# A change to a kernel

A Trainium2 kernel in Tile. Each change is traced through the code before it is run; then its result is given, and at the end why.

## The inputs

From the reference program:

~~~python
D_MODEL = 1024
BATCH = 1
SEQ = 1024
DEPTH = 1
DEC_BATCH = 8
DEC_SEQ = 8
PAST_LEN = 8192
PAGE_SIZE = 128
MIX_WIDTH = D_MODEL
W_A = MIX_WIDTH // 4
W_B = MIX_WIDTH // 4
W_C = MIX_WIDTH // 4
W_D = MIX_WIDTH - W_A - W_B - W_C
CONV_W = 4
RG_HEADS = 4
RG_HD = W_A // RG_HEADS
RG_C = 8.0
SSD_HEAD_DIM = 64
SSD_HEADS = W_B // SSD_HEAD_DIM
SSD_GROUPS = 2
SSD_STATE = 64
SSD_CHUNK = 64
SSD_BC = SSD_GROUPS * SSD_STATE
SSD_CONV_CH = W_B + 2 * SSD_BC
GDN_HEAD_DIM = 64
GDN_HEADS = W_C // GDN_HEAD_DIM
GDN_CHUNK = 64
GDN_CONV_CH = 3 * W_C
S5_GROUP = 16
S5_GROUPS = W_D // S5_GROUP
S5_STATE = 64
ALPHA = (2.0 * DEPTH) ** 0.25
BETA_OUT = (8.0 * DEPTH) ** -0.25
IN_SPLITS = (W_A, W_A,
             SSD_CONV_CH, SSD_HEADS, W_B,
             GDN_CONV_CH, GDN_HEADS, GDN_HEADS, W_C,
             W_D, W_D)
IN_COLS = sum(IN_SPLITS)
kernel_name = "hybrid_rglru_ssd_gdn_s5_step"
F32 = jnp.float32
_first_inputs = setup_inputs
_narrow_inputs = setup_inputs
~~~

The reference program's inputs, by name, type and shape:

~~~text
x_prompt: float32 [1, 1024, 1024]
x_sample: float32 [8, 8, 1024]
cache_rglru_conv: float32 [1, 8, 3, 256]
state_rglru: float32 [1, 8, 256]
cache_ssd_conv: float32 [1, 8, 3, 512]
state_ssd: float32 [1, 8, 4, 64, 64]
cache_gdn_conv: float32 [1, 8, 3, 768]
state_gdn: float32 [1, 8, 4, 64, 64]
state_s5_re: float32 [1, 8, 16, 64]
state_s5_im: float32 [1, 8, 16, 64]
w_in: float32 [1, 1024, 2828]
w_out: float32 [1, 1024, 1024]
ln_g: float32 [1, 1024]
ln_b: float32 [1, 1024]
rg_conv_w: float32 [1, 4, 256]
rg_conv_b: float32 [1, 256]
rg_gate_a_w: float32 [1, 4, 64, 64]
rg_gate_a_b: float32 [1, 256]
rg_gate_x_w: float32 [1, 4, 64, 64]
rg_gate_x_b: float32 [1, 256]
rg_lambda: float32 [1, 256]
ssd_conv_w: float32 [1, 4, 512]
ssd_conv_b: float32 [1, 512]
ssd_dt_bias: float32 [1, 4]
ssd_a_log: float32 [1, 4]
ssd_d: float32 [1, 4]
ssd_norm_w: float32 [1, 256]
gdn_conv_w: float32 [1, 4, 768]
gdn_conv_b: float32 [1, 768]
gdn_dt_bias: float32 [1, 4]
gdn_a_log: float32 [1, 4]
gdn_norm_w: float32 [1, 64]
s5_lambda_re: float32 [1, 16, 64]
s5_lambda_im: float32 [1, 16, 64]
s5_log_dt: float32 [1, 16]
s5_b_re: float32 [1, 16, 64, 16]
s5_b_im: float32 [1, 16, 64, 16]
s5_c_re: float32 [1, 16, 16, 64]
s5_c_im: float32 [1, 16, 16, 64]
s5_d: float32 [1, 256]
s5_glu_w: float32 [1, 256, 256]
s5_glu_b: float32 [1, 256]
~~~

## The kernel

This version passes the check below. Parts that the changes do not touch are left out, as marked.

~~~python
import math
from contextlib import ExitStack
import concourse.bass as bass
import concourse.tile as tile
from concourse import mybir
from concourse._compat import with_exitstack
F32 = mybir.dt.float32
F32R = mybir.dt.float32r
F16 = mybir.dt.float16
BF = mybir.dt.bfloat16
I32 = mybir.dt.int32
AF = mybir.ActivationFunctionType
OP = mybir.AluOpType
# ... lines 14 to 16 left out
P = 128
NP = 1024
NS = 64
T = NP + NS
CL = NP + 88
SW = CL + 3
NB = 8
ALPHA = 2.0 ** 0.25
BLOCKS = ((0, 320), (320, 704), (704, 1088))
C_AX, C_AG, C_XBC, C_DT, C_BG, C_QKV, C_BD, C_CG, C_DU, C_DG = (
    0, 256, 512, 1024, 1028, 1284, 2052, 2060, 2316, 2572)
def seqs(ap):
    return ap.rearrange("p (b e) -> p b e", e=11)
def toks(ap):
    return ap.rearrange("p (b e) -> p b e", e=8)
@with_exitstack
def hybrid_step(ctx, tc, I, O, dbg=None):
    nc = tc.nc
    mm = nc.tensor.matmul
    tr = nc.tensor.transpose
    act = nc.scalar.activation
    V = nc.vector
    G = nc.gpsimd
    tt, ts, stt = V.tensor_tensor, V.tensor_scalar, V.scalar_tensor_tensor
    I = {k: v[0] if k not in ("x_prompt", "x_sample") else v for k, v in I.items()}
    con = ctx.enter_context(tc.tile_pool(name="con", bufs=1))
    xp = ctx.enter_context(tc.tile_pool(name="xp", bufs=1))
    wp = ctx.enter_context(tc.tile_pool(name="wp", bufs=3))
    sm = ctx.enter_context(tc.tile_pool(name="sm", bufs=8))
# ... lines 46 to 51 stand in the diff
    uid = [0]
    def nm(s):
        uid[0] += 1
        return f"{s}_{uid[0]}"
# ... lines 56 to 61 stand in the diff
        return bp.tile([P, 256], dt, name=nm(name), tag="t")
    def tmp2(name="u", dt=F32):
        return bp.tile([P, 512], dt, name=nm(name), tag="u", bufs=1)
    def small(shape, dt=F32, name="m"):
        n = 4 * math.prod(shape[1:])
        return sm.tile(shape, dt, name=nm(name), tag="m%d" % n, bufs={144: 5, 72: 1, 64: 4, 48: 2}.get(n, 8))
    def bank(name="p", tag="b"):
        return pm.tile([P, 512], F32, name=nm(name), tag=tag)
    def run(g):
        for _ in g:
            pass
    def merge(*streams):
        live = [[g, 0.0, w] for g, w in streams]
        while live:
            e = min(live, key=lambda e: e[1] / e[2])
            try:
                c = next(e[0])
                e[1] += c
                yield c
            except StopIteration:
                live.remove(e)
    def dump(name, ap):
        if dbg is not None and name in dbg:
# ... lines 85 to 87 left out
    def row(a):
        return a.rearrange("(o d) -> o d", o=1)
    xs2 = I["x_sample"].rearrange("b j d -> (b j) d")
    xp2 = I["x_prompt"][0]
    def load_x(i, x):
        n = NS if i == 0 else P
        nc.sync.dma_start(x[:n, :1024], xs2 if i == 0 else xp2[P * (i - 1):P * i])
        return x, n
    w_in = I["w_in"].rearrange("(k p) e -> p k e", p=P)
    def load_w(parts, kn=4, pool=None):
# ... lines 98 to 102 left out
        for k0 in range(0, 8, kn):
            wr = wp.tile([P, 536], F32, name=nm("wr"), tag="wr", bufs=2)
# ... lines 105 to 110 left out
                hv_, lv = (wp.tile([P, 536], F32R, name=nm(t), tag=t)[:, :kn * n].rearrange("p (k n) -> p k n", k=kn) for t in ("wh", "wl"))
# ... lines 112 to 119 left out
    G.iota(it, pattern=[[1, P]], base=0, channel_multiplier=-1)
# ... lines 121 to 123 left out
    ts(idf, it, 0, None, op0=OP.is_equal)
    xh = xp.tile([P, 8, T], F32R, name="xh", tag="xh")
    xl = xp.tile([P, 8, T], F32R, name="xl", tag="xl")
    for i in range(9):
        x, n = load_x(i, strip(cs, name="x"))
        c0 = 0 if i == 0 else NS + P * (i - 1)
        for q in range(2):
            px = bank("px")
            pv = px.rearrange("p (k t) -> p k t", k=4)
            for k in range(4):
                kk = 4 * q + k
# ... lines 135 to 141 stand in the diff
    idb = const([P, P], BF, "idb")
    V.tensor_copy(idb, idf)
# ... lines 144 to 157 stand in the diff
    ts(negp, tri, -1.0, 1e30, op0=OP.add, op1=OP.mult)
    ts(negs, tris[:NS, :NS], -1.0, 1e30, op0=OP.add, op1=OP.mult)
# ... lines 160 to 162 left out
    for l in range(6):
# ... lines 164 to 166 left out
        nb = P // (2 * m)
        G.affine_select(v, v, pattern=[[-2 * m, nb], [0, m]], compare_op=OP.is_ge, fill=0.0, base=-m, channel_multiplier=1)
        G.affine_select(v, v, pattern=[[2 * m, nb], [0, m]], compare_op=OP.is_ge, fill=0.0, base=2 * m - 1, channel_multiplier=-1)
# ... lines 170 to 179 left out
    mexp = const([P, 4], F32, "mexp")
# ... lines 181 to 185 left out
    at = [0]
# ... lines 187 to 190 left out
    for key, k in (("gdn_conv_w", 6), ("ssd_conv_w", 4)):
        add_rows(key, I[key].rearrange("j (t c) -> (j t) c", c=P), 4 * k)
    for key, k in (("gdn_conv_b", 6), ("ssd_conv_b", 4), ("rg_gate_a_b", 2), ("rg_gate_x_b", 2), ("s5_glu_b", 2)):
        add_rows(key, I[key].rearrange("(t c) -> t c", c=P), k)
    rows["gdn_norm_w"] = at[0]
    for hh in range(2):
# ... lines 197 to 200 left out
    for key in ("rg_conv_b", "rg_lambda", "ssd_norm_w"):
# ... lines 202 to 208 left out
    def col(key, i):
        return pcol[:, rows[key] + i:rows[key] + i + 1]
    hv = const([P, 20], F32, "hv")
    for i, key in enumerate(("ssd_dt_bias", "gdn_dt_bias", "ssd_a_log", "gdn_a_log", "ssd_d")):
        G.dma_start(hv[:, 4 * i:4 * i + 4], row(I[key]).to_broadcast([P, 4]))
    nega = const([P, 8], F32, "nega")
# ... lines 215 to 232 left out
        ps = pg.tile([P, 512], F32, name=nm("pg"), tag="g")
# ... lines 234 to 239 left out
    def gemm_ch(c0, evac):
        w = load_w([(c0, c0 + P)])
        for a, b in BLOCKS:
            gemm_block(w, a, b, evac)
            yield 3.7
    flip = [0]
    def copy_out(dst, src):
        flip[0] ^= 1
        if flip[0]:
            act(dst, src, AF.Copy)
        else:
            V.tensor_copy(dst, src)
# ... lines 252 to 255 left out
        def evac(a, b, o):
            if a == 0:
                copy_out(seqs(s[:, 1027:SW])[:, :, 3:11], toks(o[:, :NS]))
                copy_out(s[:, 3:3 + b - NS], o[:, NS:])
            else:
                copy_out(s[:, 3 + a - NS:3 + b - NS], o)
# ... lines 262 to 278 left out
    def new_tails():
        return tmp("tails")[:, :162].rearrange("p (t e) -> p t e", e=27)
    def store_tails(gt, nt, oi):
        t = 0
        while t < nt:
            n = min(4, nt - t)
            pt = bank("pt")
            for j in range(n):
                tr(pt[:27, j * P:(j + 1) * P], gt[:, t + j], idf)
            o = tmp2("tl")
            copy_out(o[:27, :n * P], pt[:27, :n * P])
            nc.sync.dma_start(O[oi][0, 0, :, t * P:(t + n) * P], o[0:3, :n * P])
            nc.sync.dma_start(O[oi + 8][0].rearrange("b r c -> (b r) c")[:, t * P:(t + n) * P], o[3:27, :n * P])
            t += n
# ... lines 293 to 298 left out
        act(u, ab, AF.Exp, scale=-1.0)
        ts(nx, x, 0.0, None, op0=OP.max)
        ts(ab, u, 2.0, None, op0=OP.add)
# ... lines 302 to 313 left out
        xc = small([P, n], name="xc")
# ... lines 315 to 342 left out
    raw = const([P, 9, 12], F32, "raw")
# ... lines 344 to 348 left out
            ps = pg.tile([P, 512], F32, name=nm("pg"), tag="g")
# ... lines 350 to 360 left out
    def decays(x, bias, na):
        xb = small([P, 9, 4], name="xb")
        tt(xb, x, bias.rearrange("p (o h) -> p o h", o=1).to_broadcast([P, 9, 4]), OP.add)
        d = softplus(xb.rearrange("p a b -> p (a b)"), 36)
        dt = const([P, 9, 4], F32, "dt")
        V.tensor_copy(dt.rearrange("p a b -> p (a b)"), d)
        da = small([P, 9, 4], name="da")
        tt(da, dt, na.rearrange("p (o h) -> p o h", o=1).to_broadcast([P, 9, 4]), OP.mult)
        daf = da.rearrange("p a b -> p (a b)")
        ps = bank("ac")
        mm(ps[:, 4:36], tri, daf[:, 4:36], start=True, stop=True)
        mm(ps[:, 0:4], tris, daf[:, 0:4], start=True, stop=True)
        mm(ps[:, 44:76], ones, daf[:, 4:36], start=True, stop=True)
        mm(ps[:, 40:44], seqm, daf[:, 0:4], start=True, stop=True)
        ac = const([P, 9, 4], F32, "ac")
        acf = ac.rearrange("p a b -> p (a b)")
        V.tensor_copy(acf, ps[:, 0:36])
        nac = const([P, 9, 4], F32, "nac")
        nacf = nac.rearrange("p a b -> p (a b)")
        ts(nacf, acf, -1.0, None, op0=OP.mult)
        ea = const([P, 9, 4], F32, "ea")
        act(ea, ac, AF.Exp)
        el = const([P, 9, 4], F32, "el")
        act(el.rearrange("p a b -> p (a b)"), ps[:, 40:76], AF.Exp)
        ed = const([P, 9, 4], F32, "ed")
        tt(ed.rearrange("p a b -> p (a b)"), ps[:, 40:76], nacf, OP.add)
        act(ed, ed, AF.Exp)
        return dt, ac, nac, ea, el, ed
    def chunk_cols(ti):
        return (0, NS) if ti == 0 else (NS + P * (ti - 1), P)
# ... lines 391 to 394 left out
    def s5(dp):
        def dk(name):
            return dp.tile([P, 512], F32, name=nm(name), tag="k", bufs=4)
        def dt_(name):
            return dp.tile([P, 512], F32, name=nm(name), tag="w", bufs=4)
# ... lines 400 to 410 left out
        for j, key in enumerate(("s5_lambda_re", "s5_lambda_im")):
            a = tmp("s5r")
            nc.scalar.dma_start(a[:8, :P], I[key].rearrange("(q g) n -> q (g n)", g=2))
            tr(pk[:, 8 * j:8 * j + 8], a[:8, :P], idf[:8, :8])
        a = tmp("s5r")
# ... lines 416 to 422 stand in the diff
        pwr = bk[:, 256:384].rearrange("p (r q s) -> p r q s", r=2, q=8)
        pwa = bk[:, 384:512].rearrange("p (r q s) -> p r q s", r=2, q=8)
        bl = dk("bl")
        br = [bl[:, j * P:(j + 1) * P].rearrange("p (q j) -> p q j", j=16) for j in range(2)]
        for j, key in enumerate(("s5_b_re", "s5_b_im")):
            nc.scalar.dma_start(br[j], I[key].rearrange("(q g) n j -> (g n) q j", g=2))
        lr, li = lam[:, 0:8], lam[:, 8:16]
        dt = small([P, 8], name="dt")
        exp_fine(dt, lam[:, 16:24], 8)
        lrd = small([P, 8], name="lrd")
# ... lines 433 to 441 stand in the diff
        k = small([P, 8], name="k")
        ts(k, ang, 1.0 / (2 * math.pi), magic, op0=OP.mult, op1=OP.add)
        ts(k, k, -magic, None, op0=OP.add)
# ... lines 445 to 450 left out
        stt(rr, k, -c3, rr, OP.mult, OP.add)
        lim = 3.1415925
        rc = small([P, 8], name="rc")
        ts(rc, rr, math.pi / 2, None, op0=OP.add)
        ts(k, rc, math.pi, -2 * math.pi, op0=OP.is_gt, op1=OP.mult)
# ... lines 456 to 465 stand in the diff
        tt(pw[:, 1, 1], un[:, 1], mag, OP.mult)
        def pr2(t, a, b):
            return t[:, 0, a:b], t[:, 1, a:b]
        am = small([P, 8], name="am")
        ts(am, pw[:, 0, 1], -1.0, None, op0=OP.add)
# ... lines 471 to 490 left out
        for r_ in range(2):
            for s in range(8):
                G.tensor_copy(pwr[:, r_, :, s], pw[:, r_, 7 - s])
            V.tensor_copy(pwa[:, r_].rearrange("p q s -> p s q"), pw[:, r_, 1:9])
        u2 = small([P, 2, 8], name="u2")
# ... lines 496 to 502 stand in the diff
        nr = small([P, 8], name="nr")
        tt(nr, sq[:, 0], sq[:, 1], OP.add)
        ts(nr, nr, -0.5, 1.5, op0=OP.mult, op1=OP.add)
        for j in range(2):
            tt(u8[:, j], u8[:, j], nr, OP.mult)
# ... lines 508 to 510 left out
        for j, key in enumerate(("s5_c_re", "s5_c_im")):
# ... lines 512 to 517 left out
        drow = tmp("drow")
        nc.scalar.dma_start(drow, row(I["s5_d"]).to_broadcast([P, 256]))
        kk = dk("kk")
        kst, dm = kk[:, :256], kk[:, 256:]
        G.affine_select(dm.rearrange("p (g i) -> p g i", i=16), drow.rearrange("p (g i) -> p g i", i=16), pattern=[[0, 16], [1, 16]],
# ... lines 523 to 536 stand in the diff
            q0 = 4 * hf
            ab = strip(dp, name="ab")[:, :1024].rearrange("p (r q s j) -> p r q s j", r=2, q=4, s=8)
            pe = [pwr[:, r_, q0:q0 + 4].unsqueeze(3).to_broadcast([P, 4, 8, 16]) for r_ in range(2)]
            be = [bb[:, r_, q0:q0 + 4].unsqueeze(2).to_broadcast([P, 4, 8, 16]) for r_ in range(2)]
# ... lines 541 to 548 left out
            for g in range(2):
                sl = slice(g * 64, (g + 1) * 64)
# ... lines 551 to 556 left out
        def lags(hf):
            tz = strip(dp, name="tz")[:, :1024].rearrange("p (g t i) -> p g t i", g=8, t=8)
            for tp in range(2):
                pt = bank("tz")
# ... lines 561 to 659 left out
        pt = bank("sf")
# ... lines 661 to 679 left out
    def gammas(wk, ti, ac, nac, heads, ptag, stag, bufs):
        n = NS if ti == 0 else P
        pr_ = bank("gam", ptag)
        pv = pr_[:n, :4 * n].rearrange("p (h t) -> p h t", h=4)
        neg = negs if ti == 0 else negp
        mm(pv, idb[:n, :n], neg.unsqueeze(1).to_broadcast([n, 4, n]), start=True, stop=False)
        for j, h in enumerate(heads):
            mm(pv[:, j], ac[:n, ti, h:h + 1].to_broadcast([n, n]), idf[:n, :n], start=False, stop=(j == 3), is_transpose=True)
        g = wk.tile([P, 4, P], F32, name=nm("gam"), tag=stag, bufs=bufs)
        for j, h in enumerate(heads):
            act(g[:n, j, :n], pv[:, j], AF.Exp, bias=nac[:n, ti, h:h + 1])
        return g
    def h4(z):
        return z.rearrange("p (h d) -> p h d", h=4)
    HO = (0, 2, 1, 3)
    def gdn(wk, up, q, k, v):
        def r1(name, tag="r", bufs=4):
# ... lines 697 to 703 stand in the diff
        nea = const([P, 9, 4], F32, "nea")
        ts(nea, ea, -1.0, None, op0=OP.mult)
        def norms(tiles):
            ps = bank("ssq")
            pv = ps[:, :36].rearrange("p (c h) -> p c h", h=4)
            for hp, s in enumerate(tiles):
                z = strip(cc, name="sq")
                act(z[:, :T], s[:, :T], AF.Square)
                for ti in range(9):
                    c0, n = chunk_cols(ti)
# ... lines 714 to 725 left out
        ts(rq8, rq, 0.125, None, op0=OP.mult)
        S = const([P, 2, P], F32, "S")
        V.memset(S, 0.0)
        def prep(ti):
            c0, n = chunk_cols(ti)
# ... lines 731 to 741 left out
            kd = r1("kd", "vk", 4)
            G.tensor_tensor(h4(kd[:n]), h4(kh[:n]), bc(ed[:n, ti], 64), OP.mult)
            pT = bank("khT", "i")
            for hp in range(2):
                tr(pT[:, hp * n:(hp + 1) * n], kh[:n, hp * P:(hp + 1) * P], idf[:n, :n])
# ... lines 747 to 755 stand in the diff
                for hp in range(2):
                    for hh in range(2):
                        sl = slice(hh * 64, hh * 64 + 64)
                        mm(pb[hh][:, y, hp], k[hp][sl, c], rhs[hp][sl, c], start=True, stop=True)
            yield 1.7
            for hh in range(2):
                for hp in range(2):
                    h = 2 * hp + hh
                    stt(A[:n, 2 * hh + hp, :n], pb[hh][:, 0, hp], beta[:n, ti, h:h + 1], gam[:n, 2 * hh + hp, :n], OP.mult, OP.mult)
                tt(Pm[:n, 2 * hh:2 * hh + 2, :n], pb[hh][:, 1], gam[:n, 2 * hh:2 * hh + 2, :n], OP.mult)
            G.affine_select(A[:n, :, :n], A[:n, :, :n], pattern=[[0, 4], [1, n]], compare_op=OP.not_equal, fill=1.0, base=0, channel_multiplier=-1)
            yield 0.1
            return dict(ti=ti, n=n, c=c, vt=vt, kd=kd, A=A, P=Pm)
# ... lines 769 to 776 stand in the diff
                for b in range(nb):
                    yield slice(b * 64, b * 64 + 64)
# ... lines 779 to 783 left out
            for l in range(3 if n == NS else 6):
                pt = pk(bank("T", "i")[:, :256])
# ... lines 786 to 790 left out
                if l == 0:
                    mm(px[:n].rearrange("p (a t) -> p a t", t=64), idh[:n, :n], idq.to_broadcast([n, 8, 64]), start=True, stop=False, skip_group_check=True)
                pX, pY = pk(px[:, :256]), pk(px[:, 256:])
                for h in range(4):
                    for s in blocks():
                        mm(pX[s, h], idp[s] if Y is None else Y[s, h], t_[s, h], start=False, stop=False, skip_group_check=True)
# ... lines 797 to 803 stand in the diff
            pe = pk(bank("E", "i")[:, :256])
            for h in range(4):
                for s in blocks():
                    mm(pe[s, h], ah[s, h, s], X[s, h], start=True, stop=False)
# ... lines 808 to 838 left out
        def state(d):
# ... lines 840 to 843 left out
            if not first:
                if ti == 0:
                    KS = [h4(bank("ks")[:n, :256]) for _ in range(2)]
                    ks = lambda h: KS[h % 2][:, h // 2]
                    qs = lambda h: KS[h % 2][:, 2 + h // 2]
                    S0s = strip(up, name="S0")[:, :1024].rearrange("p (z b v) -> p z b v", z=2, b=8)
# ... lines 850 to 862 stand in the diff
                                sl = slice(hh * 64, hh * 64 + 64)
                                for b in range(8):
                                    mm(KS[hh][:, 2 * y + hp], msk[sl, b], S0[hp][sl, b], start=(b == 0), stop=(b == 7))
# ... lines 866 to 885 left out
            if ti == 0:
                for hp in range(2):
                    pe = bank("els")
                    e = r1("elx")[:NS, :P]
                    V.tensor_copy(e.rearrange("p (h d) -> p h d", h=2), bc(el[:NS, 0, 2 * hp:2 * hp + 2], 64))
                    mm(pe[:, 0:8], e, sel0, start=True, stop=True)
                    els = small([P, 8], name="els")
                    V.tensor_copy(els, pe[:, 0:8])
# ... lines 894 to 900 stand in the diff
                    tt(S0[hp], S0[hp], ps.rearrange("p (b v) -> p b v", b=8), OP.add)
                    nc.sync.dma_start(O[15][0].rearrange("b (z hh) k v -> z (hh k) b v", hh=2)[hp], S0[hp])
            else:
                ps = bank("dS")
                for hp in range(2):
                    mm(ps[:, hp * P:(hp + 1) * P], kd[:, hp * P:(hp + 1) * P], W[:, hp * P:(hp + 1) * P], start=True, stop=True)
                for hp in range(2):
                    for hh in range(2):
                        sl = slice(hh * 64, hh * 64 + 64)
# ... lines 910 to 927 left out
            rs = small([P, 4], name="ors")
# ... lines 929 to 932 left out
            tt(h4(on)[:n], h4(o)[:n], bc(rs[:n], 64), OP.mult)
            pt = bank("oT")
# ... lines 935 to 949 stand in the diff
            else:
                yield from merge((state(ds[ti]), 3.5), (make(nx), 9.0))
        po = tmp("Sout")[:, :P].rearrange("p (z v) -> p z v", z=2)
        for hh in range(2):
            sl = slice(hh * 64, hh * 64 + 64)
            V.tensor_copy(po[sl], S[sl, :, sl])
        nc.sync.dma_start(O[7][0, 0].rearrange("(z hh) k v -> (hh k) z v", hh=2), po)
    def ssd(wk, up, x, BT, CT):
        def r1(name):
# ... lines 959 to 968 stand in the diff
        V.tensor_copy(elh[64:], el[64:, :, 2:4])
        Hs = const([P, 2, 64], F32, "Hs")
        V.memset(Hs, 0.0)
        def chunk(ti):
            c0, n = chunk_cols(ti)
# ... lines 974 to 987 left out
            gam = gammas(wk, ti, ac, nac, (0, 1, 2, 3), "b", "b2", 2)
            yield 0.6
            pcb = [bank("cb0"), bank("cb1")]
            for g in range(2):
                sl = slice(g * 64, g * 64 + 64)
                mm(pcb[g][:n, :n], BT[sl, c], CT[sl, c], start=True, stop=True)
            M = g2("M")
# ... lines 995 to 1019 stand in the diff
            if ti == 0:
                sample_state(bt, xw, st)
            else:
                pst = bank("st")
                for g in range(2):
                    sl = slice(g * 64, g * 64 + 64)
# ... lines 1026 to 1033 left out
            rs = small([P, 1], name="yrs")
# ... lines 1035 to 1037 left out
            pt = bank("yT")
            for j in range(2):
                tr(pt[:, j * n:(j + 1) * n], y[:n, j * P:(j + 1) * P], idf[:n, :n])
            for j in range(2):
                act(x[j][:, c], pt[:, j * n:(j + 1) * n], AF.Copy, scale=col("ssd_norm_w", j))
            yield 0.2
        def sample_off(c, st):
            h0 = strip(up, name="h0T")[:, :1024].rearrange("p (g z m) -> p g z m", g=2, z=4)
            for g in range(2):
                ph = bank("h0T")
                for bp_ in range(4):
                    tr(ph[:, bp_ * P:(bp_ + 1) * P], st[:, g, 2 * bp_:2 * bp_ + 2].rearrange("p b n -> p (b n)"), idf)
                copy_out(h0[:, g].rearrange("p z m -> p (z m)"), ph)
            selg = r1("selg").rearrange("p (g m) -> p g m", g=2)
            G.memset(selg, 0.0)
            for g in range(2):
                for b2 in range(2):
                    V.tensor_copy(selg[g * 64:(g + 1) * 64, g, b2 * 64:(b2 + 1) * 64], idf[g * 64:(g + 1) * 64, g * 64:(g + 1) * 64])
            bcm = r1("bcm").rearrange("p (z t) -> p z t", z=4)
            G.memset(bcm, 0.0)
            for b2 in range(2):
                for bp_ in range(4):
                    G.memset(bcm[b2 * 64:(b2 + 1) * 64, bp_, 8 * (2 * bp_ + b2):8 * (2 * bp_ + b2) + 8], 1.0)
            pc = bank("ctr")
            for g in range(2):
                mm(pc[:, g * NS:(g + 1) * NS], selg[:, g], CT[:, c], start=True, stop=True)
# ... lines 1064 to 1067 left out
            for g in range(2):
                for bp_ in range(4):
                    mm(py[:NS, g * P:(g + 1) * P], cm[:, g, bp_], h0[:, g, bp_], start=(bp_ == 0), stop=(bp_ == 3))
            return py
        def sample_state(bt, xw, st):
            for g in range(2):
                e = r1("elx")[:NS, :P]
                V.tensor_copy(e.rearrange("p (h d) -> p h d", h=2), bc(el[:NS, 0, 2 * g:2 * g + 2], 64))
                pe = bank("els")
                mm(pe[:, 0:8], e, sel0, start=True, stop=True)
                els = small([P, 8], name="els")
                V.tensor_copy(els, pe[:, 0:8])
                bm = g2("bm").rearrange("p h t -> p (h t)").rearrange("p (b n) -> p b n", b=8)
                tt(bm[:NS], bt[:NS, g * 64:g * 64 + 64].unsqueeze(1).to_broadcast([NS, 8, 64]), bc(selq, 64), OP.mult)
                ps = bank("hs")
                mm(ps, xw[:NS, g * P:(g + 1) * P], bm[:NS].rearrange("p b n -> p (b n)"), start=True, stop=True)
# ... lines 1084 to 1090 stand in the diff
        o = tmp("ho")
        V.tensor_copy(o[:, :P], pt[:, :P])
        for g in range(2):
            nc.sync.dma_start(O[5][0, 0].rearrange("(g hh) p n -> g (hh p) n", hh=2)[g], o[:, g * 64:(g + 1) * 64])
    def rglru(wk, up, xc):
        gw = wk.tile([P, 4, P], F32, name=nm("gw"), tag="b2", bufs=2).rearrange("p (j i) m -> p j i m", j=2)
        G.memset(gw, 0.0)
        for j, key in enumerate(("rg_gate_a_w", "rg_gate_x_w")):
            for i in range(2):
                for hh in range(2):
                    sl = slice(hh * 64, hh * 64 + 64)
# ... lines 1102 to 1108 left out
        hf = small([P, 2, 9], name="hfin")
# ... lines 1110 to 1135 left out
        pt = bank("hf")
        for i in range(2):
            tr(pt[:9, i * P:(i + 1) * P], hf[:, i], idf)
        o = tmp("hfo")
        V.tensor_copy(o[:9], pt[:9, :256])
# ... lines 1141 to 1148 stand in the diff
        keep_tail(s, tails[:, i])
        if silu:
            silu_compact(s, acc)
        return s if silu else acc
    tails = new_tails()
    z = {}
    def in_c():
        for i in (2, 3, 0, 1, 4, 5):
            z[i] = yield from conv_in(C_QKV, "cache_gdn_conv", "gdn_conv_w", "gdn_conv_b", i, 6, cs, tails)
# ... lines 1158 to 1265 stand in the diff
        'ssd_dt_bias', 'ssd_a_log', 'ssd_d', 'ssd_norm_w', 'gdn_conv_w', 'gdn_conv_b', 'gdn_dt_bias', 'gdn_a_log',
        'gdn_norm_w', 's5_lambda_re', 's5_lambda_im', 's5_log_dt', 's5_b_re', 's5_b_im', 's5_c_re', 's5_c_im',
# ... lines 1268 to 1271 left out
def kernel(**inputs):
# ... lines 1273 to 1281 left out
    for i, shape in enumerate(_OUTS):
        outs.append(nc.dram_tensor(f"out_{i}_dram", shape, F32, kind="ExternalOutput").ap())
# ... lines 1284 to 1287 left out
~~~

## The check

Each version is built for the chip and then run in the instruction-level simulator with its race detector on. The run must end, and the outputs must be finite and agree with the reference within bounds. A version can fail by a data race, a semaphore race, a deadlock, NaN or inf, wrong values, a read of memory that it has not written, or a refusal by the build. The simulator fills memory that was never written with NaN and refuses most reads of bytes that still belong to an earlier tile. Tile gives a tile its slot at its first write; tiles of one tag take their slots in the order in which the code first writes them, while other ready work may be reordered; a deadlock over slots is found when the kernel is built. The race detector takes semaphore waits and drains, with what follows from them, as order. Queue order serves between TensorE's matmuls and transposes, except in the row-tile case below; on another engine it does not order a compute instruction's write after an earlier compute instruction's read, whatever the distance. It also counts as data races, when nothing orders them, two engines on one PSUM bank and 32-partition quadrant, reads included; two matmuls from different row tiles of one tiling mode into one bank and quadrant; and two Pool instructions in which different Q7 cores both read or both write the same 16 partitions, the cores being counted from each operand's start partition. A wait on an engine's compute instruction covers its earlier compute instructions. Most reads of SBUF or PSUM bytes last written under another tensor's name are refused, padding included.

## Change 1, to the kernel above

~~~diff
--- before.py
+++ after.py
@@ -46,6 +46,8 @@
     bp = ctx.enter_context(tc.tile_pool(name="bp", bufs=2))
     cs = ctx.enter_context(tc.tile_pool(name="cs", bufs=6))
     cc = ctx.enter_context(tc.tile_pool(name="cc", bufs=2))
+    dp_ = tc.tile_pool(name="dp", bufs=11, reuse_waits="tile")
+    dp = dp_.__enter__()
     pg = ctx.enter_context(tc.tile_pool(name="pg", bufs=2, space=PS))
     pm = ctx.enter_context(tc.tile_pool(name="pm", bufs=3, space=PS))
     dr = ctx.enter_context(tc.tile_pool(name="dr", bufs=1, space=DR))
@@ -56,6 +58,9 @@
     def const(shape, dt=F32, name="c"):
         n = nm(name)
         return con.tile(shape, dt, name=n, tag=n)
+    def early(shape, dt=F32, name="c"):
+        n = nm(name)
+        return dp.tile(shape, dt, name=n, tag=n, bufs=1)
     def strip(pool, dt=F32, name="s"):
         return pool.tile([P, SW], dt, name=nm(name), tag="s")
     def tmp(name="t", dt=F32):
@@ -135,7 +140,7 @@
                 tr(pv[:, k, :n], x[:n, kk * P:(kk + 1) * P], idf[:n, :n])
             act(xh[:, 4 * q:4 * q + 4, c0:c0 + n], pv[:, :, :n], AF.Copy)
             tt(xl[:, 4 * q:4 * q + 4, c0:c0 + n], pv[:, :, :n], xh[:, 4 * q:4 * q + 4, c0:c0 + n].bitcast(F32), OP.subtract)
-    tri = const([P, P], F32, "tri")
+    tri = early([P, P], F32, "tri")
     ts(tri, it, 0, None, op0=OP.is_ge)
     idh = const([P, P], F16, "idh")
     V.tensor_copy(idh, idf)
@@ -144,14 +149,14 @@
     idp = const([P, 64], F16, "idp")
     for b in range(2):
         V.tensor_copy(idp[b * 64:(b + 1) * 64], idf[b * 64:(b + 1) * 64, b * 64:(b + 1) * 64])
-    ones = const([P, P], F32, "ones")
+    ones = early([P, P], F32, "ones")
     V.memset(ones, 1.0)
-    seqm = const([P, P], F32, "seqm")
+    seqm = early([P, P], F32, "seqm")
     sv = seqm.rearrange("p (b j) -> p b j", j=8)
     ov = ones.rearrange("p (b j) -> p b j", j=8)
     G.affine_select(sv, ov, pattern=[[-8, 16], [0, 8]], compare_op=OP.is_ge, fill=0.0, base=0, channel_multiplier=1)
     G.affine_select(sv, sv, pattern=[[8, 16], [0, 8]], compare_op=OP.is_ge, fill=0.0, base=7, channel_multiplier=-1)
-    tris = const([P, P], F32, "tris")
+    tris = early([P, P], F32, "tris")
     tt(tris, tri, seqm, OP.mult)
     negp = const([P, P], BF, "negp")
     negs = const([NS, NS], BF, "negs")
@@ -416,7 +421,7 @@
         nc.scalar.dma_start(a[:8, P:P + 2], I["s5_log_dt"].rearrange("(q g) -> q g", g=2))
         V.tensor_copy(a[:8, :P].rearrange("p (g n) -> p g n", g=2), bc(a[:8, P:P + 2], 64))
         tr(pk[:, 16:24], a[:8, :P], idf[:8, :8])
-        lam = const([P, 24], F32, "lam")
+        lam = early([P, 24], F32, "lam")
         V.tensor_copy(lam, pk[:, :24])
         bk = dk("bk")
         bb = bk[:, 0:256].rearrange("p (r q j) -> p r q j", r=2, q=8)
@@ -433,9 +438,9 @@
         tt(lrd, lr, dt, OP.mult)
         ang = small([P, 8], name="ang")
         tt(ang, li, dt, OP.mult)
-        mag = const([P, 8], F32, "mag")
+        mag = early([P, 8], F32, "mag")
         exp_fine(mag, lrd, 8)
-        mag8 = const([P, 8], F32, "mag8")
+        mag8 = early([P, 8], F32, "mag8")
         tt(mag8, mag, mag, OP.mult)
         tt(mag8, mag8, mag8, OP.mult)
         tt(mag8, mag8, mag8, OP.mult)
@@ -456,10 +461,10 @@
         tt(rc, rc, k, OP.add)
         ts(rc, rc, lim, -lim, op0=OP.min, op1=OP.max)
         ts(rr, rr, lim, -lim, op0=OP.min, op1=OP.max)
-        un = const([P, 2, 8], F32, "un")
+        un = early([P, 2, 8], F32, "un")
         act(un[:, 0], rc, AF.Sin)
         act(un[:, 1], rr, AF.Sin)
-        pw = const([P, 2, 9, 8], F32, "pw")
+        pw = early([P, 2, 9, 8], F32, "pw")
         V.memset(pw[:, 0, 0], 1.0)
         V.memset(pw[:, 1, 0], 0.0)
         tt(pw[:, 0, 1], un[:, 0], mag, OP.mult)
@@ -496,7 +501,7 @@
         cmul((u2[:, 0], u2[:, 1]), (un[:, 0], un[:, 1]), (un[:, 0], un[:, 1]), [8])
         u4 = small([P, 2, 8], name="u4")
         cmul((u4[:, 0], u4[:, 1]), (u2[:, 0], u2[:, 1]), (u2[:, 0], u2[:, 1]), [8])
-        u8 = const([P, 2, 8], F32, "u8")
+        u8 = early([P, 2, 8], F32, "u8")
         cmul((u8[:, 0], u8[:, 1]), (u4[:, 0], u4[:, 1]), (u4[:, 0], u4[:, 1]), [8])
         sq = small([P, 2, 8], name="sq")
         tt(sq, u8, u8, OP.mult)
@@ -523,14 +528,14 @@
                         compare_op=OP.is_equal, fill=0.0, base=112, channel_multiplier=-1)
         kv = kst.rearrange("p (q g i) -> p q g i", q=8, g=2)
         dv = dm.rearrange("p (q g i) -> p q g i", q=8, g=2)
-        hin = const([P, 2, 64], F32, "hin")
+        hin = early([P, 2, 64], F32, "hin")
         ph = bank("hin")
         for j, key in enumerate(("state_s5_re", "state_s5_im")):
             a = tmp("h0")
             nc.scalar.dma_start(a[:64, :P], I[key].rearrange("b (q g) n -> (b q) (g n)", g=2))
             tr(ph[:, j * 64:(j + 1) * 64], a[:64, :P], idf[:64, :64])
         V.tensor_copy(hin, ph[:, :P].rearrange("p (a b) -> p a b", a=2))
-        sf = const([P, 2, 72], F32, "sf")
+        sf = early([P, 2, 72], F32, "sf")
         pk0, pk1 = bank("k0"), bank("k1")
         pkk = [z[:, :P].rearrange("p (q i) -> p q i", i=16) for z in (pk0, pk1)]
         def sums(hf):
@@ -697,7 +702,7 @@
             return wk.tile([P, 256], F32, name=nm(name), tag=tag, bufs=bufs)
         def f16(name, tag, n, bufs):
             return wk.tile([P, n], F16, name=nm(name), tag=tag, bufs=bufs)
-        dt, ac, nac, ea, el, ed = decays(raw[:, :, 8:12], hv[:, 4:8], nega[:, 4:8])
+        dt, ac, nac, ea, el, ed = dec_c
         beta = const([P, 9, 4], F32, "beta")
         act(beta, raw[:, :, 4:8], AF.Tanh, scale=0.5)
         ts(beta, beta, 0.5, 0.5, op0=OP.mult, op1=OP.add)
@@ -747,9 +752,9 @@
             for hp in range(2):
                 copy_out(k[hp][:, c], pT[:, hp * n:(hp + 1) * n])
             yield 0.2
-            gam = gammas(wk, ti, ac, nac, HO, "i", "g", 3)
+            gam = gammas(wk, ti, ac, nac, HO, "i", "g", 2)
             yield 0.6
-            A = wk.tile([P, 4, P], F32, name=nm("A"), tag="g", bufs=3)
+            A = wk.tile([P, 4, P], F32, name=nm("A"), tag="g", bufs=2)
             Pm = wk.tile([P, 4, P], F32, name=nm("Pm"), tag="py", bufs=4)
             pb = [bank("kq", "i")[:n, :4 * n].rearrange("p (y z t) -> p y z t", y=2, z=2) for _ in range(2)]
             for y, rhs in enumerate((k, q)):
@@ -769,8 +774,8 @@
         def invert(d):
             n, A = d["n"], d["A"]
             nb = n // 64
-            ah = f16("ah", "ah", 512, 2).rearrange("p (h t) -> p h t", h=4)
-            al = f16("al", "ah2", 512, 2).rearrange("p (h t) -> p h t", h=4)
+            ah = f16("ah", "ah", 512, 1).rearrange("p (h t) -> p h t", h=4)
+            al = f16("al", "ah2", 512, 1).rearrange("p (h t) -> p h t", h=4)
             V.tensor_copy(ah[:n, :, :n], A[:n, :, :n])
             G.tensor_tensor(al[:n, :, :n], A[:n, :, :n], ah[:n, :, :n], OP.subtract)
             def blocks():
@@ -797,7 +802,7 @@
                 for h in range(4):
                     for s in blocks():
                         mm(pY[s, h], t_[s, h], idp[s] if Y is None else Y[s, h], start=False, stop=h == 3, skip_group_check=True)
-                XY = f16("XY", "XY", 512, 3)
+                XY = f16("XY", "XY", 512, 2)
                 act(XY[:n], px[:n], AF.Copy)
                 X, Y = pk(XY[:, :256]), pk(XY[:, 256:])
                 yield 0.7
@@ -850,13 +855,13 @@
                     S0 = [S0s[:, z] for z in range(2)]
                     for hp in range(2):
                         nc.sync.dma_start(S0[hp], I["state_gdn"].rearrange("b (z hh) k v -> z (hh k) b v", hh=2)[hp])
-                    sqm = wk.tile([P, 4, P], F32, name=nm("sqm"), tag="g", bufs=3).rearrange("p h t -> p (h t)").rearrange("p (b e j) -> p b e j", b=8, e=8)
+                    sqm = wk.tile([P, 4, P], F32, name=nm("sqm"), tag="g", bufs=2).rearrange("p h t -> p (h t)").rearrange("p (b e j) -> p b e j", b=8, e=8)
                     G.memset(sqm, 0.0)
                     for b in range(8):
                         G.memset(sqm[:, b, b], 1.0)
                     for hp in range(2):
                         for y, src in enumerate((k, q)):
-                            msk = wk.tile([P, 4, P], F32, name=nm("mk"), tag="g", bufs=3).rearrange("p h t -> p (h t)").rearrange("p (b t) -> p b t", b=8)
+                            msk = wk.tile([P, 4, P], F32, name=nm("mk"), tag="g", bufs=2).rearrange("p h t -> p (h t)").rearrange("p (b t) -> p b t", b=8)
                             tt(msk.rearrange("p b (e j) -> p b e j", j=8), src[hp][:, c].rearrange("p (e j) -> p e j", j=8).unsqueeze(1).to_broadcast([P, 8, 8, 8]),
                                sqm, OP.mult)
                             for hh in range(2):
@@ -894,7 +899,7 @@
                     ps = bank("dS")
                     for hh in range(2):
                         h = 2 * hp + hh
-                        wm = wk.tile([P, 4, P], F32, name=nm("wm"), tag="g", bufs=3).rearrange("p h t -> p (h t)").rearrange("p (b v) -> p b v", b=8)
+                        wm = wk.tile([P, 4, P], F32, name=nm("wm"), tag="g", bufs=2).rearrange("p h t -> p (h t)").rearrange("p (b v) -> p b v", b=8)
                         tt(wm[:NS], h4(W)[:NS, h].unsqueeze(1).to_broadcast([NS, 8, 64]), bc(selq, 64), OP.mult)
                         mm(ps[hh * 64:hh * 64 + 64], kd[:NS, h * 64:(h + 1) * 64], wm[:NS].rearrange("p b v -> p (b v)"), start=True, stop=True)
                     G.tensor_tensor(S0[hp], S0[hp], bc(els, 64), OP.mult)
@@ -935,15 +940,16 @@
             for hp in range(2):
                 tr(pt[:, hp * n:(hp + 1) * n], on[:n, hp * P:(hp + 1) * P], idf[:n, :n])
             for hp in range(2):
-                copy_out(v[hp][:, c], pt[:, hp * n:(hp + 1) * n])
+                act(v[hp][:, c], pt[:, hp * n:(hp + 1) * n], AF.Copy, scale=col("gdn_norm_w", 0))
+            done.add(ti)
             yield 0.2
         yield 1.0
         ds = {}
         def make(ti):
             ds[ti] = yield from prep(ti)
             yield from invert(ds[ti])
-        seq = (1, 2, 3, 4, 5, 6, 7, 8, 0)
-        yield from make(1)
+        seq = tuple(range(9))
+        yield from make(0)
         for ti, nx in zip(seq, seq[1:] + (None,)):
             if nx is None:
                 yield from state(ds[ti])
@@ -959,10 +965,10 @@
             return wk.tile([P, 256], F32, name=nm(name), tag="b1", bufs=5)
         def g2(name):
             return wk.tile([P, 4, P], F32, name=nm(name), tag="b2", bufs=2)
-        dt, ac, nac, ea, el, ed = decays(raw[:, :, 0:4], hv[:, 0:4], nega[:, 0:4])
+        dt, ac, nac, ea, el, ed = dec_b
         wd = const([P, 9, 4], F32, "wd")
         tt(wd, ed, dt, OP.mult)
-        drow = const([P, 4, 64], F32, "drow")
+        drow = wk.tile([P, 4, 64], F32, name="drowb", tag="drow")
         V.tensor_copy(drow, bc(hv[:, 16:20], 64))
         elh = const([P, 9, 2], F32, "elh")
         V.tensor_copy(elh[:64], el[:64, :, 0:2])
@@ -995,25 +1001,26 @@
             for h in range(4):
                 stt(M[:n, h, :n], gam[:n, h, :n], dt[:n, ti, h:h + 1], pcb[h // 2][:n, :n], OP.mult, OP.mult)
             yield 0.5
+            if ti == 0:
+                st = strip(up, name="st0")[:, :1024].rearrange("p (g b n) -> p g b n", g=2, b=8)
+                for g in range(2):
+                    nc.sync.dma_start(st[:, g], I["state_ssd"].rearrange("b (g hh) p n -> g (hh p) b n", hh=2)[g])
             py = bank("yd")
             for h in range(4):
                 mm(py[:n, h * 64:(h + 1) * 64], M[:n, h, :n], h4(xt)[:n, h], start=True, stop=True)
             y = r1("y")
             G.tensor_tensor(h4(y)[:n], h4(xt)[:n], drow[:n], OP.mult)
             tt(y[:n], py[:n, :256], y[:n], OP.add)
-            if ti == 0:
-                st = strip(up, name="st0")[:, :1024].rearrange("p (g b n) -> p g b n", g=2, b=8)
-                for g in range(2):
-                    nc.sync.dma_start(st[:, g], I["state_ssd"].rearrange("b (g hh) p n -> g (hh p) b n", hh=2)[g])
             if ti != 1:
                 if ti == 0:
                     yo = sample_off(c, st)
                     yof = lambda h: yo[:n, h * 64:(h + 1) * 64]
                 else:
+                    pyo = [bank("yo0"), bank("yo1")]
                     for g in range(2):
                         sl = slice(g * 64, g * 64 + 64)
-                        mm(pcb[g][:, 128:256], CT[sl, c], Hs[sl].rearrange("p h d -> p (h d)"), start=True, stop=True)
-                    yof = lambda h: pcb[h // 2][:, 128 + 64 * (h % 2):192 + 64 * (h % 2)]
+                        mm(pyo[g][:, :P], CT[sl, c], Hs[sl].rearrange("p h d -> p (h d)"), start=True, stop=True)
+                    yof = lambda h: pyo[h // 2][:, 64 * (h % 2):64 + 64 * (h % 2)]
                 for h in range(4):
                     stt(h4(y)[:n, h], yof(h), ea[:n, ti, h:h + 1], h4(y)[:n, h], OP.mult, OP.add)
             yield 1.2
@@ -1084,7 +1091,7 @@
                 G.tensor_tensor(st[:, g], st[:, g], bc(els, 64), OP.mult)
                 tt(st[:, g], st[:, g], ps.rearrange("p (b n) -> p b n", b=8), OP.add)
                 nc.sync.dma_start(O[13][0].rearrange("b (g hh) p n -> g (hh p) b n", hh=2)[g], st[:, g])
-        for ti in (1, 2, 3, 4, 5, 6, 7, 8, 0):
+        for ti in range(9):
             yield from chunk(ti)
         pt = bank("hT")
         tr(pt[:, :P], Hs.rearrange("p h d -> p (h d)"), idf)
@@ -1141,8 +1148,10 @@
         nc.sync.dma_start(O[3][0], o[0:1])
         nc.sync.dma_start(O[11][0], o[1:9])
         return out
-    with tc.tile_pool(name="dp", bufs=11, reuse_waits="tile") as dp:
-        s5(dp)
+    s5(dp)
+    dec_c = decays(raw[:, :, 8:12], hv[:, 4:8], nega[:, 4:8])
+    dec_b = decays(raw[:, :, 0:4], hv[:, 0:4], nega[:, 0:4])
+    dp_.__exit__(None, None, None)
     def conv_in(c0, key, wkey, bkey, i, nt, pool, tails, silu=True):
         s = yield from gemm_strip(c0, key, i, pool)
         acc = conv(s, wkey, bkey, i, nt)
@@ -1158,108 +1167,107 @@
         store_tails(tails, 6, 6)
     run(in_c())
     q, k, v = (z[0], z[1]), (z[2], z[3]), (z[4], z[5])
-    up = ctx.enter_context(tc.tile_pool(name="up", bufs=6, reuse_waits="tile"))
-    wk_ = tc.tile_pool(name="wk", bufs=1, reuse_waits="tile")
-    wk = wk_.__enter__()
-    zb, xc, hA = [], [], []
+    up = ctx.enter_context(tc.tile_pool(name="up", bufs=8, reuse_waits="tile"))
+    wk = ctx.enter_context(tc.tile_pool(name="wk", bufs=1, reuse_waits="tile"))
+    done = set()
+    mix = [None] * 8
+    def gate(c0, pool):
+        g = strip(pool, name="gate")
+        def evac(a, b, o):
+            act(g[:, a:b], o, AF.Tanh, scale=0.5)
+            stt(g[:, a:b], g[:, a:b], 1.0, o, OP.add, OP.mult)
+        yield from gemm_ch(c0, evac)
+        return g
     def side():
+        bw_ = tc.tile_pool(name="bw", bufs=1, reuse_waits="tile")
+        bw = bw_.__enter__()
+        tails, xc, zb = new_tails(), [], []
+        for i in range(2):
+            xc.append((yield from conv_in(C_AX, "cache_rglru_conv", "rg_conv_w", "rg_conv_b", i, 2, up, tails, silu=False)))
+        store_tails(tails, 2, 2)
+        hA = yield from rglru(bw, up, xc)
+        for i in range(2):
+            g = yield from gate(C_AG + P * i, up)
+            stt(toks(g[:, :NS]), toks(g[:, :NS]), 0.5, seqs(hA[i][:, NP:CL])[:, :, 3:11], OP.mult, OP.mult)
+            stt(g[:, NS:T], g[:, NS:T], 0.5, hA[i][:, :NP], OP.mult, OP.mult)
+            mix[i] = g
         tails = new_tails()
         for i in range(4):
             zb.append((yield from conv_in(C_XBC, "cache_ssd_conv", "ssd_conv_w", "ssd_conv_b", i, 4, up, tails)))
         store_tails(tails, 4, 4)
-        tails = new_tails()
+        yield from merge((ssd(bw, up, zb[0:2], zb[2], zb[3]), 30.0), (gates_cd(), 44.0))
+        mix[2:4] = zb[0:2]
+        bw_.__exit__(None, None, None)
+        yield from project()
+    gc = [None] * 2
+    def gates_cd():
         for i in range(2):
-            xc.append((yield from conv_in(C_AX, "cache_rglru_conv", "rg_conv_w", "rg_conv_b", i, 2, up, tails, silu=False)))
-        store_tails(tails, 2, 2)
-    def mixers():
-        yield from ssd(wk, up, zb[0:2], zb[2], zb[3])
-        hA.extend((yield from rglru(wk, up, xc)))
-    run(merge((gdn(wk, up, q, k, v), 100.0), (side(), 66.0)))
-    def split(m, pools_):
-        h_ = strip(pools_[0], F32R, name="mh")[:, :T]
-        l_ = strip(pools_[1], F32R, name="ml")[:, :T]
-        act(h_, m[:, :T], AF.Copy)
-        tt(l_, m[:, :T], h_.bitcast(F32), OP.subtract)
-        return h_, l_
-    def gate(c0, fin_):
-        g = strip(up, name="gate")
-        def evac(a, b, o):
-            act(g[:, a:b], o, AF.Tanh, scale=0.5)
-            stt(g[:, a:b], g[:, a:b], 1.0, o, OP.add, OP.mult)
-        yield from gemm_ch(c0, evac)
-        fin_(g)
-        return g
-    mix = [None] * 8
-    def fin_d(i):
-        def f(g):
+            g = yield from gate(C_DG + P * i, up)
             y = strip(up, name="yD")
             nc.sync.dma_start(y[:, :T], zd_d[i])
             gv = g[:, :T].rearrange("p (c t) -> p c t", t=8)
             stt(gv, gv, 0.25, y[:, :T].rearrange("p (t c) -> p c t", t=8), OP.mult, OP.mult)
-        return f
-    def fin_a(i):
-        def f(g):
-            stt(toks(g[:, :NS]), toks(g[:, :NS]), 0.5, seqs(hA[i][:, NP:CL])[:, :, 3:11], OP.mult, OP.mult)
-            stt(g[:, NS:T], g[:, NS:T], 0.5, hA[i][:, :NP], OP.mult, OP.mult)
-        return f
-    def gates_cd():
+            mix[6 + i] = g
         for i in range(2):
-            g = yield from gate(C_CG + P * i, lambda g: stt(g[:, :T], v[i][:, :T], col("gdn_norm_w", 0), g[:, :T], OP.mult, OP.mult))
-            mix[4 + i] = split(g, (cs, cs))
-        for i in range(2):
-            g = yield from gate(C_DG + P * i, fin_d(i))
-            mix[6 + i] = split(g, ((cs, cs), (cc, cc))[i])
-    run(merge((mixers(), 40.0), (gates_cd(), 44.0)))
-    wk_.__exit__(None, None, None)
-    fin = ctx.enter_context(tc.tile_pool(name="fin", bufs=8, reuse_waits="tile"))
-    for i in range(2):
-        mix[2 + i] = split(zb[i], (fin, fin))
-    def gates_a():
-        for i in range(2):
-            g = yield from gate(C_AG + P * i, fin_a(i))
-            mix[i] = split(g, (fin, fin))
-    run(gates_a())
-    woh = xp.tile([P, 8, 1024], F32R, name="woh", tag="xh")
-    wol = xp.tile([P, 8, 1024], F32R, name="wol", tag="xl")
-    w_out = I["w_out"].rearrange("(k p) e -> p k e", p=P)
-    for k_ in range(8):
-        wr = strip(up, name="wo")[:, :1024]
-        nc.sync.dma_start(wr, w_out[:, k_])
-        act(woh[:, k_], wr, AF.Copy)
-        tt(wol[:, k_], wr, woh[:, k_].bitcast(F32), OP.subtract)
-    lnp = []
-    for key in ("ln_g", "ln_b"):
-        t = strip(up, name="ln")[:, :1024]
-        nc.sync.dma_start(t, row(I[key]).to_broadcast([P, 1024]))
-        lnp.append(t)
-    for i in range(9):
-        n = NS if i == 0 else P
-        c0 = 0 if i == 0 else NS + P * (i - 1)
-        x, _ = load_x(i, strip(up, name="x"))
-        y = strip(up, name="y")
-        st = small([P, 2, 6], name="bn")
-        for hf in range(2):
-            ps = pg.tile([P, 512], F32, name=nm("pg"), tag="g")
-            e = slice(hf * 512, hf * 512 + 512)
-            c = slice(c0, c0 + P)
-            for k_ in range(8):
-                mm(ps, mix[k_][0][:, c], woh[:, k_, e], start=(k_ == 0), stop=False)
-                mm(ps, mix[k_][0][:, c], wol[:, k_, e], start=False, stop=False)
-                mm(ps, mix[k_][1][:, c], woh[:, k_, e], start=False, stop=(k_ == 7))
-            stt(y[:n, e], x[:n, e], ALPHA, ps[:n], OP.mult, OP.add)
-            V.bn_stats(st[:n, hf], y[:n, e])
-        mv = small([P, 2], name="mv")
-        V.bn_aggr(mv[:n], st[:n])
-        v1 = small([P, 1], name="v1")
-        ts(v1[:n], mv[:n, 1:2], 1e-5, None, op0=OP.add)
-        rs = small([P, 1], name="rs")
-        G.tensor_tensor(rs[:n], v1[:n], mexp[:n, 0:1], OP.pow)
-        nb = small([P, 1], name="nb")
-        stt(nb[:n], mv[:n, 0:1], -1.0, rs[:n], OP.mult, OP.mult)
-        act(y[:n, :1024], y[:n, :1024], AF.Identity, bias=nb[:n], scale=rs[:n])
-        G.tensor_tensor(y[:n, :1024], y[:n, :1024], lnp[0][:n], OP.mult)
-        G.tensor_tensor(y[:n, :1024], y[:n, :1024], lnp[1][:n], OP.add)
-        nc.sync.dma_start(O[1].rearrange("b j d -> (b j) d") if i == 0 else O[0][0, P * (i - 1):P * i], y[:n, :1024])
+            gc[i] = yield from gate(C_CG + P * i, cc)
+    def project():
+        xq = ctx.enter_context(tc.tile_pool(name="xq", bufs=2, reuse_waits="tile"))
+        woh = xp.tile([P, 8, 1024], F32R, name="woh", tag="xh")
+        wol = xp.tile([P, 8, 1024], F32R, name="wol", tag="xl")
+        w_out = I["w_out"].rearrange("(k p) e -> p k e", p=P)
+        for k_ in range(8):
+            for e in (slice(0, 512), slice(512, 1024)):
+                wr = wp.tile([P, 536], F32, name=nm("wo"), tag="wr", bufs=2)[:, :512]
+                nc.sync.dma_start(wr, w_out[:, k_, e])
+                act(woh[:, k_, e], wr, AF.Copy)
+                tt(wol[:, k_, e], wr, woh[:, k_, e].bitcast(F32), OP.subtract)
+        lnp = []
+        for key in ("ln_g", "ln_b"):
+            t = strip(up, name="ln")[:, :1024]
+            nc.sync.dma_start(t, row(I[key]).to_broadcast([P, 1024]))
+            lnp.append(t)
+        for i in range(9):
+            c0, n = chunk_cols(i)
+            c = slice(c0, c0 + n)
+            y = xq.tile([P, 1024], F32, name=nm("y"), tag="y")
+            load_x(i, y)
+            while i not in done:
+                yield 0.5
+            for j in range(2):
+                stt(v[j][:, c], v[j][:, c], 1.0, gc[j][:, c], OP.mult, OP.mult)
+            mh, ml = [], []
+            for k0 in (0, 4):
+                h_, l_ = (wp.tile([P, 536], F32R, name=nm(t), tag=t)[:, :4 * n].rearrange("p (k n) -> p k n", k=4) for t in ("wh", "wl"))
+                for k_ in range(4):
+                    m = (v[k0 + k_ - 4] if k0 + k_ in (4, 5) else mix[k0 + k_])[:, c]
+                    act(h_[:, k_], m, AF.Copy)
+                    tt(l_[:, k_], m, h_[:, k_].bitcast(F32), OP.subtract)
+                    mh.append(h_[:, k_])
+                    ml.append(l_[:, k_])
+            st = small([P, 2, 6], name="bn")
+            for hf in range(2):
+                ps = pg.tile([P, 512], F32, name=nm("pg"), tag="g")
+                e = slice(hf * 512, hf * 512 + 512)
+                for k_ in range(8):
+                    mm(ps[:n], mh[k_], woh[:, k_, e], start=(k_ == 0), stop=False)
+                    mm(ps[:n], mh[k_], wol[:, k_, e], start=False, stop=False)
+                    mm(ps[:n], ml[k_], woh[:, k_, e], start=False, stop=(k_ == 7))
+                stt(y[:n, e], y[:n, e], ALPHA, ps[:n], OP.mult, OP.add)
+                V.bn_stats(st[:n, hf], y[:n, e])
+                yield 5.2
+            mv = small([P, 2], name="mv")
+            V.bn_aggr(mv[:n], st[:n])
+            v1 = small([P, 1], name="v1")
+            ts(v1[:n], mv[:n, 1:2], 1e-5, None, op0=OP.add)
+            rs = small([P, 1], name="rs")
+            G.tensor_tensor(rs[:n], v1[:n], mexp[:n, 0:1], OP.pow)
+            nb = small([P, 1], name="nb")
+            stt(nb[:n], mv[:n, 0:1], -1.0, rs[:n], OP.mult, OP.mult)
+            act(y[:n], y[:n], AF.Identity, bias=nb[:n], scale=rs[:n])
+            G.tensor_tensor(y[:n], y[:n], lnp[0][:n], OP.mult)
+            G.tensor_tensor(y[:n], y[:n], lnp[1][:n], OP.add)
+            nc.sync.dma_start(O[1].rearrange("b j d -> (b j) d") if i == 0 else O[0][0, P * (i - 1):P * i], y[:n])
+    run(merge((gdn(wk, up, q, k, v), 110.0), (side(), 280.0)))
 _INS = ['x_prompt', 'x_sample', 'cache_rglru_conv', 'state_rglru', 'cache_ssd_conv', 'state_ssd', 'cache_gdn_conv',
         'state_gdn', 'state_s5_re', 'state_s5_im', 'w_in', 'w_out', 'ln_g', 'ln_b', 'rg_conv_w', 'rg_conv_b',
         'rg_gate_a_w', 'rg_gate_a_b', 'rg_gate_x_w', 'rg_gate_x_b', 'rg_lambda', 'ssd_conv_w', 'ssd_conv_b',
~~~

### Trace

**Step 1. Hunks, in order.**
- Pool `dp` (bufs=11) now opens before `pg`, `pm`, `dr`.
- `early` makes one-slot tiles in `dp`. It takes `tri`, `ones`, `seqm`, `tris`, `lam`, `mag`, `mag8`, `un`, `pw`, `u8`, `hin`, `sf` out of `con`.
- gdn: `dec_c` comes from outside. Tag `g` goes 3→2, `ah`/`ah2` 2→1, `XY` 3→2. `v` is written by `act` with scale `gdn_norm_w`, `done.add(ti)` is new, and the order is 0..8.
- ssd: `dec_b` comes from outside, `drow` sits in the passed pool, `st0` is loaded earlier, `pyo` takes two new "b" banks, and the order is 0..8.
- Both `decays` calls run before `dp` closes.
- `up` goes 6→8 strips, `wk` stays open, and `bw` and `xq` are new.
- `side` now holds rglru, gate A, ssd, gates C/D and `project`, all merged with gdn.

**Step 2. Early tiles.** Is `tri`, `ones`, `tris` or `seqm` read after `dp_.__exit__`? The printed readers are in `decays`, and both calls precede the exit. `gammas` reads `negp`, `negs`, `idb` and `idf`, all still in `con`. `raw`, `hv` and `nega` are made before `s5`. Lines 714-725 and 808-838 are left out, so nothing is claimed for them.

**Step 3. Space.** SW = 1024+88+3 = 1115, so a strip is 4460 B.
- `up` grows by 8960 B, its slots being padded to 32 B.
- `wk` loses `b1` (5120) and `b2` (4096), which return in `bw` with `drow` (1024).
- `g` saves 2048, `ah`/`ah2` save 2048, `XY` saves 1024.
- `con` loses 2048+96+32+32+64+576+64+512+576 = 4000 B, plus the old `drow` at 1024 B.

The net is 8960+1024-5120-5024 = -160 B against the old `up`+`wk` phase. `xq` (8192 B) follows `bw` (at least 10240 B). No growth results.

**Step 4. Tag `g` with two slots.** Can sample chunk 0 lock it? `merge((state(ds[ti]), 3.5), (make(nx), 9.0))` starts `state` first, and the printed part emits `sqm` and four `msk` with no yield between them. `sqm` keeps one slot and the masks rotate through the other. `gam` and `A` of chunk 1 follow. A later `wm` needs one slot, frees it after its matmul, and does not need chunk 1. If lines 840-843 hold no yield, the order is safe. `XY` is first written only after the matmuls that read the old level, so two slots are enough.

**Step 5. PSUM banks "b" (3).** ssd now runs beside gdn. `pcb` is fully read by the `stt` into `M` before `yield 0.5`. `py` is read by `tt(y...)` before `pyo`. `pyo[0]` and `pyo[1]` are separate banks for the two row tiles, so these two row tiles do not write one bank; by the Trainium skill's PSUM page, different row tiles cannot access the same bank at the same time. Each bank here is freed by its own readers.

**Step 6. Projection.** `wh`/`wl` have 536 columns against 4*128 = 512 used. For i = 0, n = 64 and `ps[:n]` is both written and read. `while i not in done` ends because gdn adds each of 0..8. `v[j][:, c]` is rewritten only after chunk i's `act`, and later chunks use other columns. The gdn norm weight is applied once, in `act`, and the `stt` now uses 1.0. An `act` Copy with a per-partition scale is already used for `ssd_norm_w`.

**Step 7. Strips of `up`: who holds the eight?** Follow first writes after rglru.
- Gate A: `g = yield from gate(C_AG + P * i, up)`; `mix[i] = g`. Two strips, last read in `project`: 2.
- `zb.append((yield from conv_in(C_XBC, ..., up, tails)))` with silu returns `s`, a strip of `up`. Four strips: 6. `zb[2]` and `zb[3]` are `BT` and `CT`, read until ssd chunk 8; `zb[0:2]` last until `project`.
- Then `merge((ssd(...), 30.0), (gates_cd(), 44.0))`. ssd emits chunk 0 up to its first yield, at the latest `yield 0.6` after `gammas`. Its count is then above 0, so `gates_cd` at 0 is chosen.
- `gates_cd` starts with `gate(C_DG, up)`, whose `evac` writes `g[:, 0:320]` before `yield 3.7`: 7. This strip becomes `mix[6]`, held until `project`.
- ssd resumes and chunk 0 writes `st0`: 8.
- With no yield between, `sample_off` takes `h0 = strip(up, name="h0T")`: the 9th.

**Step 8. Can one of the eight be freed before `h0T` is written?**
- `mix[0]`, `mix[1]`, `mix[6]`, `zb[0]`, `zb[1]`: their last reads are in `project`. That code needs `woh` in tag `xh`, hence all gates done. The D gate needs `yD` from `up`, which stands behind `h0T` in the tag's order.
- `zb[2]`, `zb[3]`: later chunks must read them first.
- `st0`: its transposes into `ph` can run, but its last use is the output DMA in `sample_state`, which needs banks `els` and `hs`. These come after `yo` in tag "b". `yo` is first written by `mm(py[...], cm[...], h0[:, g, bp_])`, which needs `h0T`. The two `ph` banks also stay held, since `copy_out` into `h0` is their reader.

Could the gdn strip `S0` or the `hA` strips help? They would only be extra holders. The eight above are enough by themselves.

**Step 9. Could reordering avoid it?** First writes within one tag keep code order, so `mix[6]`'s strip precedes `h0T` whatever other work moves. Later chunks of ssd need "b" banks behind `yo`, so `BT` and `CT` stay held. The wait `h0T` → slot → `st0` → `hs` bank → `yo` → `h0T` is closed. The former order placed chunk 0 last, with no gate A strips held at that time.

**Step 10. Weighing.** Space, banks, values and the moved constants close on the printed lines. The ninth live strip in an eight-slot tag does not, and it does not depend on timing. The forecast is a slot deadlock found when the kernel is built. The remaining doubt is the left-out lines of `gemm_block` and the builder's handling of pools.

Verdict before the run: it deadlocks (chance of passing: 14 in 100).

### Result

The version deadlocked.

~~~text
DeadlockException: Deadlock detected!
Tile h0T_777_4661 (needed by I-4667, InstActivation from kernel.py::254) is waiting for a slot of tag 's' of pool 'up' (bufs=8); all of that tag's slots are held by gate_561_3123, gate_597_3374, gate_753_4525, st0_774_4650, z_629_3597, z_656_3801, z_687_4072, z_714_4245.
Tile elx_799_4806 (needed by I-4807, InstTensorCopy from kernel.py::1082) is waiting for a slot of tag 'b1' of pool 'bw' (bufs=5); all of that tag's slots are held by bg_752_4523, bt_750_4519, elx_794_4793, xw_751_4521, y_776_4658.
Tile bm_802_4812 (needed by I-4813, InstTensorTensor from kernel.py::1088) is waiting for a slot of tag 'b2' of pool 'bw' (bufs=2); all of that tag's slots are held by bm_797_4799, cm_783_4693.
Tile wh_934_5491 (needed by I-5493, InstActivation from kernel.py::119) is waiting for a slot of tag 'wh' of pool 'wp' (bufs=3); all of that tag's slots are held by wh_849_5004, wh_852_5010, wh_931_5485.
Tile wr_1008_5862 (needed by I-5863, InstDMACopy from kernel.py::113) is waiting for a slot of tag 'wr' of pool 'wp' (bufs=2); all of that tag's slots are held by wr_1005_5856, wr_933_5489.
Tile pg_899_5303 (needed by I-5304, InstMatmult from kernel.py::241) is waiting for a slot of tag 'g' of pool 'pg' (bufs=2); all of that tag's slots are held by pg_854_5014, pg_874_5134.
Tile vt_961_5655 (needed by I-5656, InstActivation from kernel.py::745) is waiting for a slot of tag 'vk' of pool 'wk' (bufs=4); all of that tag's slots are held by kd_704_4178, kd_827_4928, vt_703_4176, vt_826_4926.
Tile Pm_974_5701 (needed by I-5813, InstTensorTensor from kernel.py::770) is waiting for a slot of tag 'py' of pool 'wk' (bufs=4); all of that tag's slots are held by Pm_710_4223, Pm_833_4952, Yf_789_4764, Yf_938_5531.
Tile T_1001_5825 (needed by I-5826, InstMatmult from kernel.py::793) is waiting for a slot of tag 'i' of pool 'pm' (bufs=3); all of that tag's slots are held by kq_975_5702, kq_976_5703, kt_959_5648.
[cut]
~~~

## Trying a fix

Steps 7 to 9 found this: h0T_777 waits behind gate_561, gate_597, gate_753, st0_774 and four z strips in `up` (bufs=8). gate_753 is the avoidable holder. Running the C gates, which use `cc`, first supplies h0T's slot without another strip. The message is cut.

~~~diff
--- before.py
+++ after.py
@@ -1203,4 +1203,6 @@
     def gates_cd():
         for i in range(2):
+            gc[i] = yield from gate(C_CG + P * i, cc)
+        for i in range(2):
             g = yield from gate(C_DG + P * i, up)
             y = strip(up, name="yD")
@@ -1209,6 +1211,4 @@
             stt(gv, gv, 0.25, y[:, :T].rearrange("p (t c) -> p c t", t=8), OP.mult, OP.mult)
             mix[6 + i] = g
-        for i in range(2):
-            gc[i] = yield from gate(C_CG + P * i, cc)
     def project():
         xq = ctx.enter_context(tc.tile_pool(name="xq", bufs=2, reuse_waits="tile"))
~~~

Six C blocks cost 22.2, so `ssd` reaches about 15 before a D gate starts, likely well past h0T. Then A gates, z strips, st0 and h0T make eight. The second yD may be ninth, but BT and CT leave through ssd work that needs no `up` strip. Space is unchanged. Left-out users of `cc` and a fault hidden behind this deadlock remain the risks. Chance of passing: 68 in 100.

The patched version passed the check.

The run confirms that `h0T` gets its slot once the C gates come first; it was not made on a chip. The patch cures the fault by moving a long-lived gate strip behind chunk 0, and keeps the change's aims. It gives up starting the D gates early. The order rests on `merge` weights, not a dependency. The second `yD` still needs `zb[2]` or `zb[3]` freed if it comes early; putting `yD` in another pool is a further place to mend.

## Why change 1 failed

The deciding rule comes from the check's terms: a slot is given at first write, and one tag's first writes keep code order. So a strip whose release needs the requested strip can never make room for it.

In the older kernel chunk 0 ran last, before any A gate, and each C or D gate was copied by `split` into `cs` or `cc`, which released its `up` strip.

On a chip. The build stops while the instructions are being ordered, so no program exists and nothing reaches a chip.

The trace in hindsight. The forecast of a slot deadlock was right. Steps 7 and 8 decided it, and the printed holders match step 7's count.

Step 4 is false in one clause: "A later `wm` needs one slot, frees it after its matmul, and does not need chunk 1." By its own order `gam` and `A` of chunk 1 fill both slots of `g`, so `wm` waits until chunk 1's readers release one.

Step 2 passes over printed readers outside `decays`, such as `ts(negp, tri, ...)` and `tt(tris, tri, seqm, OP.mult)`; they also come before the exit, so its answer stands. The byte sums of step 3 recount correctly (4000 B and -160 B). Step 4 rests on left-out lines for `state`, step 7 on those before `gammas` and in `gemm_block`; the holder list settles the latter. The message does not settle the doubt about pools, but the patched version changes no pool and no `bufs`, and it passed.

To carry over. When a change keeps results longer in a shared tag, or moves work that takes temporary tiles from it, list every live holder at each first write in the tag. Where they fill its slots, check that some holder can be released without the tile being requested.
